# A change to a kernel

A Trainium2 kernel in raw Bass. Each change is traced through the code before it is run; then its result is given, and at the end why.

## The inputs

From the reference program:

~~~python
D_MODEL = 1024
BATCH = 1
SEQ = 1024
DEPTH = 1
ROPE_THETA = 10000.0
EPS = 1e-6
Q_BLOCK = 128
MLA_HEADS = 4
MLA_Q_RANK = 256
MLA_KV_RANK = 256
MLA_NOPE_DIM = 128
MLA_ROPE_DIM = 64
MLA_V_DIM = 128
DIFF_HEADS = 4
DIFF_QK_DIM = 64
DIFF_V_DIM = 2 * DIFF_QK_DIM
MIX_WIDTH = MLA_HEADS * MLA_V_DIM + DIFF_HEADS * DIFF_V_DIM
IN_SPLITS = (MLA_Q_RANK, MLA_KV_RANK, MLA_ROPE_DIM,
             DIFF_HEADS * 2 * DIFF_QK_DIM, DIFF_HEADS * 2 * DIFF_QK_DIM, DIFF_HEADS * DIFF_V_DIM)
IN_COLS = sum(IN_SPLITS)
N_GROUPS = 4
EXPERTS_PER_GROUP = 8
N_EXPERTS = N_GROUPS * EXPERTS_PER_GROUP
TOP_K = 2
D_EXPERT = 512
MOE_BLOCK = 128
CHUNK = 64
N_MIXERS = 2
CONV_WIDTH = 3
N_HEADS = 16
HEAD_DIM = D_MODEL // N_HEADS
LEFT_CHUNKS = 8
BAND = (LEFT_CHUNKS + 1) * CHUNK
MAX_REL_DIST = 256
N_REL = 2 * MAX_REL_DIST + 1
D_FF = (((8 * D_MODEL + 2) // 3 + 255) // 256) * 256
N_CONV_LAYERS = (DEPTH + N_MIXERS - 1) // N_MIXERS
N_ATTN_LAYERS = DEPTH // N_MIXERS
N_ADA = 6
def setup_inputs(seed=0):
    out = dict(first_inputs(seed))
    for name, value in second_inputs(seed + 1).items():
        if name != "x":
            out[name + "_2"] = value
    return out
def setup_inputs(seed=0):
    import zlib
    import numpy as np
    out = dict(_drawn_inputs(seed))
    spreads = {}
    factors = {'norm1_g': 8.0,
     'q_a_norm_g': 8.0,
     'w_q_up': 2.856,
     'kv_a_norm_g': 8.0,
     'lambda_q1': 8.0,
     'lambda_k1': 2.744,
     'lambda_q2': 200.0,
     'lambda_k2': 2.971,
     'subln_g': 8.0,
     'norm2_g': 4.373,
     'b_router_group': 8.0,
     'b_router_expert': 8.0,
     'norm_gains_2': 3.707}
    for name, (base, spread) in spreads.items():
        noise = np.random.default_rng([zlib.crc32(name.encode()), seed]).standard_normal(out[name].shape)
        drawn = base * np.exp(spread * noise) if base else spread * noise
        out[name] = __import__('jax').numpy.asarray(drawn.astype(out[name].dtype))
    for name, factor in factors.items():
        out[name] = (out[name] * factor).astype(out[name].dtype)
    return out
~~~

## The kernel

This version passes the check below. Parts that the changes do not touch are left out, as marked.

~~~python
from contextlib import ExitStack
import numpy as np
import concourse.bass as bass
from concourse import mybir
ALU = mybir.AluOpType
ACT = mybir.ActivationFunctionType
F32 = mybir.dt.float32
F32R = mybir.dt.float32r
U32 = mybir.dt.uint32
AX_X = mybir.AxisListType.X
ds = bass.ds
P = 128
# ... lines 13 to 16 left out
HALF = 512
# ... lines 18 to 20 left out
DQK = 64
QH = NOPE + ROPE
# ... lines 23 to 51 left out
def sum_rows(pe, out, acc, ones):
    for h in range(2):
        cols = slice(h * HALF, (h + 1) * HALF)
# ... lines 55 to 89 left out
def diff_attention(nc, g, a, h_t, h_at, jobs):
    scale = float(DQK) ** -0.5
# ... lines 92 to 96 left out
    with ExitStack() as ctx:
# ... lines 98 to 106 left out
        names = ("ident_in c_in lam_in rows_in rows_clear cs_in lat_w_in x_in0 x_in1 x_in2 x_in3 x_in4 x_in5 x_in6 x_in7 "
                 "sec_in0 sec_in1 sec_in2 sec_in3 sec_in4 sec_in5 sec_in6 sec_in7 c_ready sq rt inv unit_done x_turned x_copied rows_turned vec_ready "
                 "part pcol_done mod_ready affine h_high h_low lw_high lw_low lam_prod lam_sum lam_exp lam_ready")
        (ident_in, c_in, lam_in, rows_in, rows_clear, cs_in, lat_w_in, x_in0, x_in1, x_in2, x_in3, x_in4, x_in5, x_in6, x_in7,
         sec_in0, sec_in1, sec_in2, sec_in3, sec_in4, sec_in5, sec_in6, sec_in7, c_ready, sq, rt, inv, unit_done, x_turned, x_copied, rows_turned,
# ... lines 112 to 115 left out
        def sb(name, shape, dt=F32):
            return ctx.enter_context(nc.sbuf_tensor("ad_" + name, shape, dt))
# ... lines 118 to 134 left out
        pt = [sb(f"pt{j}", [P, NT, HALF], F32R) for j in range(2)]
        oo = sb("oo", [P, HALF])
# ... lines 137 to 146 left out
        po = ctx.enter_context(nc.psum_tensor("ad_po", [P, HALF], F32))
        pj = ctx.enter_context(nc.psum_tensor("ad_pj", [P, HALF], F32))
# ... lines 149 to 182 left out
        halves = (slice(0, HALF), slice(HALF, T))
# ... lines 184 to 197 left out
        with nc.Block(no_gpsimd_drain=True) as block:
# ... lines 199 to 244 left out
            def _(sp):
# ... lines 246 to 261 left out
                sp.dma_start(g.ident[:], a["const_ident"]).then_inc(ident_in, 16)
# ... lines 263 to 279 left out
                sp.wait_ge(unit_done, NT)
# ... lines 281 to 309 left out
            def _(pe):
# ... lines 311 to 318 left out
                def turn_x(n):
                    pe.wait_ge(unit_done, n + 1)
                    if n >= 2:
                        pe.wait_ge(x_copied, n - 1)
                    for k in range(KD):
                        o = pe.transpose(ps[:, n % 2, k * P:(k + 1) * P], x_rows[:, n, k * P:(k + 1) * P], g.ident[:])
# ... lines 325 to 385 left out
                def turn(s):
# ... lines 387 to 391 left out
                    for n in range(NT):
                        o = pe.transpose(ptr[:, n, :], e0[s % 2][:, n * P:(n + 1) * P], g.ident[:])
                    o.then_inc(turned, 1)
                def turn_v(h):
                    pe.wait_ge(pj_out, 2 * (3 * h + 2) + 2)
                    pe.wait_ge(pt_low, NT * h + 1)
                    for n in range(NT):
                        o = pe.transpose(ptr[:, n, :], raw[2][:, n * P:(n + 1) * P], g.ident[:])
# ... lines 400 to 428 left out
                for n in range(NT):
                    turn_x(n)
                    if n == 4:
                        pe.wait_ge(rows_in, 16 * 9)
                        for q in range(2):
                            o = pe.transpose(rows_t[:, q, :], vrow[:, q, :], g.ident[:])
# ... lines 435 to 465 left out
            def _(act):
# ... lines 467 to 478 left out
                def latent_root(j):
                    act.wait_ge(ssq, j + 1)
                    act.activation(lroot[j], pss, ACT.Sqrt, bias=g.eps[:], scale=1.0 / QR).then_inc(rooted, 1)
# ... lines 482 to 498 left out
                def exponent(s, m):
# ... lines 500 to 505 left out
                    act.activation(e0[b][:] if m == 0 else e1[:], ps[:, m, :], ACT.Exp, bias=nm[:, b, m:m + 1], scale=scale,
                                   accum_out=sm[:, b, m:m + 1]).then_inc(expd, 1)
                def normalise(s):
                    b = s % 2
                    act.wait_ge(combined, s + 1)
                    act.activation(e0[b][:], e0[b][:], ACT.Copy, scale=ri[:, b, 0:1]).then_inc(probs, 1)
# ... lines 512 to 527 left out
                def square(n):
# ... lines 529 to 533 left out
                    act.activation(root[:, n:n + 1], ssx[:, n:n + 1], ACT.Sqrt, bias=g.eps[:], scale=1.0 / D).then_inc(rt, 1)
                def scale_x(n):
                    act.wait_ge(inv, n + 1)
                    act.activation(x_rows[:, n, :], x_rows[:, n, :], ACT.Copy, scale=rstd[:, n:n + 1]).then_inc(unit_done, 1)
# ... lines 538 to 649 left out
            def _(dve):
# ... lines 651 to 713 left out
                def find_max(s, m):
# ... lines 715 to 718 left out
                    dve.tensor_scalar(nm[:, b, m:m + 1], mx[:, b, m:m + 1], -scale, None, ALU.mult).then_inc(nmax, 1)
# ... lines 720 to 913 left out
def mla_attention(nc, g, a, finished, jobs):
    scale = float(QH) ** -0.5
# ... lines 916 to 929 left out
    with ExitStack() as ctx:
# ... lines 931 to 936 left out
        def sb(name, shape, dt=F32):
            return ctx.enter_context(nc.sbuf_tensor("am_" + name, shape, dt))
# ... lines 939 to 948 left out
        pt = [sb(f"pt{j}", [P, NT, HALF], F32R) for j in range(2)]
# ... lines 950 to 956 left out
        po = ctx.enter_context(nc.psum_tensor("am_po", [P, HALF], F32))
        pj = ctx.enter_context(nc.psum_tensor("am_pj", [P, HALF], F32))
        assert nc.sbuf_base <= f.at
        halves = (slice(0, HALF), slice(HALF, T))
# ... lines 961 to 964 left out
        with nc.Block(no_gpsimd_drain=True) as block:
# ... lines 966 to 1020 left out
            def _(pe):
# ... lines 1022 to 1032 left out
                def turn_v(h, hf):
                    pj_free(place["t", h, hf])
                    pe.wait_ge(pj_out, place["v", h, 1] + 1)
                    for n in range(4):
                        o = pe.transpose(pj[:, n * P:(n + 1) * P], vraw[:, hf * HALF + n * P:hf * HALF + (n + 1) * P], g.ident[:])
# ... lines 1038 to 1059 left out
                def turn(s):
# ... lines 1061 to 1063 left out
                    for n in range(NT):
                        o = pe.transpose(ptr[:, n, :], e[s % 2][:, n * P:(n + 1) * P], g.ident[:])
# ... lines 1066 to 1098 left out
            def _(act):
# ... lines 1100 to 1131 left out
                def exponent(s):
# ... lines 1133 to 1136 left out
                    act.activation(e[b][:], ps[:, b, :], ACT.Exp, bias=nm[:, b:b + 1], scale=scale, accum_out=sm[:, b:b + 1]).then_inc(expd, 1)
                def weight(s):
                    b = s % 2
                    act.wait_ge(summed, s + 1)
                    act.activation(e[b][:], e[b][:], ACT.Copy, scale=ri[:, b:b + 1]).then_inc(probs, 1)
# ... lines 1142 to 1171 left out
            def _(dve):
# ... lines 1173 to 1200 left out
                def find_max(s):
# ... lines 1202 to 1205 left out
                    dve.tensor_scalar(nm[:, b:b + 1], mx[:, b:b + 1], -scale, None, ALU.mult).then_inc(nmax, 1)
# ... lines 1207 to 1244 left out
def attention_out(nc, g, a, mix_b, consts, load_router, w_in, b_in, jobs):
    with ExitStack() as ctx:
# ... lines 1247 to 1254 left out
        def sb(name, shape, dt=F32):
            return ctx.enter_context(nc.sbuf_tensor("po_" + name, shape, dt))
# ... lines 1257 to 1276 left out
        halves = (slice(0, HALF), slice(HALF, D))
# ... lines 1278 to 1281 left out
        with nc.Block(no_gpsimd_drain=True) as block:
# ... lines 1283 to 1323 left out
            def _(pe):
# ... lines 1325 to 1352 left out
                def turn(n):
# ... lines 1354 to 1358 left out
                    for k in range(KD):
                        o = pe.transpose(turn_at(n)[:, k * P:(k + 1) * P], hrow[:, n % 2, k * P:(k + 1) * P], g.ident[:])
# ... lines 1361 to 1405 left out
            def _(act):
# ... lines 1407 to 1417 left out
                def square_root(h):
# ... lines 1419 to 1421 left out
                    act.activation(root[:, h % 2, :], spot, ACT.Sqrt, bias=g.eps[:], scale=1.0 / P).then_inc(rooted, 1)
# ... lines 1423 to 1428 left out
                def square_x(n):
# ... lines 1430 to 1436 left out
                    act.activation(rs[:, 1, n:n + 1], rs[:, 0, n:n + 1], ACT.Sqrt, bias=g.eps[:], scale=1.0 / D).then_inc(x_root, 1)
# ... lines 1438 to 1594 left out
def router_constants(nc, where, a, w_in, b_in, c_in):
    def sb(name, shape):
        return where.enter_context(nc.sbuf_tensor("r_" + name, shape, F32, side="right"))
# ... lines 1598 to 1608 left out
def route(nc, g, a, consts, c_in):
    with ExitStack() as ctx:
        step, ex, prefix, done, gated, spread, table, known, listed, owners, owned = sems(nc, g, "r_step r_ex r_prefix r_done r_gated r_spread r_table r_known r_listed "
                                                                                             "r_owners r_owned")
        def sb(name, shape, dt=F32):
            return ctx.enter_context(nc.sbuf_tensor("r_" + name, shape, dt))
# ... lines 1615 to 1651 left out
        pp = ctx.enter_context(nc.psum_tensor("r_pp", [P, HALF], F32))
        pn = ctx.enter_context(nc.psum_tensor("r_pn", [P, HALF], F32))
        prt = ctx.enter_context(nc.psum_tensor("r_prt", [P, MAX_BLOCKS], F32))
        pow_ = ctx.enter_context(nc.psum_tensor("r_pow", [P, HALF], F32))
        NE = NT * EXPERTS
        with nc.Block(no_gpsimd_drain=True) as block:
            @block.tensor
            def _(pe):
# ... lines 1660 to 1667 left out
                pe.matmul(pow_[0:1, 0:P], owner[:], g.ident[:], start=True, stop=True).then_inc(owned, 1)
# ... lines 1669 to 1787 left out
def experts(nc, g, a, finished, ahead, load_conv):
    PIECES, RAW, CUT = 12, E_RAW, 6
    with ExitStack() as ctx:
# ... lines 1791 to 1795 left out
        def sb(name, shape, dt=F32):
            return ctx.enter_context(nc.sbuf_tensor("e_" + name, shape, dt))
# ... lines 1798 to 1807 left out
        py = ctx.enter_context(nc.psum_tensor("e_py", [P, D], F32))
# ... lines 1809 to 1820 left out
        with nc.Block(no_gpsimd_drain=True) as block:
# ... lines 1822 to 1872 left out
            def _(pe):
                def turn_x(b, r):
                    pe.wait_ge(got[b], 16 * r)
                    by_residue = xg[b][:].rearrange("p (q k) -> p k q", k=KD)
                    for k in range(KD):
                        o = pe.transpose(px[:, k, :], by_residue[:, k, :], g.ident[:])
# ... lines 1879 to 1890 left out
                def turn_a(j):
                    pe.wait_ge(act_ready, j + 1)
                    for k in range(KE):
                        o = pe.transpose(pa[:, k, :], at[:, k * P:(k + 1) * P], g.ident[:])
                    o.then_inc(a_turned, 1)
                def down(j, first, slot):
                    pe.wait_ge(a_low, j + 1)
                    pe.wait_ge(y_copied, j + 1)
                    for p in range(4):
                        pe.wait_ge(low, first + p + 1)
                        s = (slot + p) % CUT
                        for h in range(2):
                            o = three_passes(pe, py[:, h * HALF:(h + 1) * HALF], [x[:, p, :] for x in att], [x[:, s, h, :] for x in w],
# ... lines 1904 to 1993 left out
                def a_leading(j):
                    act.wait_ge(a_turned, j + 1)
                    act.activation(att[0][:], pa[:], ACT.Copy).then_inc(a_high, 1)
                def store_y(j, b):
                    act.wait_ge(y_copied, j + 2)
                    act.dma_start(y_rows[ds(j, 1)].squeeze(0), yo[:, b, :]).then_inc(y_out[b], 16)
                def step(j, b):
                    for p in range(2):
                        leading(PIECES * j + 4 + p, 4 + p, j + 1)
                    silu(j)
                    for p in range(2, 4):
                        leading(PIECES * j + 4 + p, 4 + p, j + 1)
                    leading_gu(j + 1, (0, 1))
                    x_leading(j + 1)
                    leading_gu(j + 1, (2, 3, 4, 5))
                    a_leading(j)
                    leading_gu(j + 1, (6, 7))
                    store_y(j - 1, b)
                m = last_pair(act)
                act.sem_inc(y_out0, 16)
                act.sem_inc(y_out1, 16)
                leading_gu(0, (0, 1))
                x_leading(0)
                leading_gu(0, range(2, 8))
                silu(0)
                leading_gu(1, (0, 1))
                x_leading(1)
                leading_gu(1, (2, 3, 4, 5))
                a_leading(0)
                leading_gu(1, (6, 7))
                with act.Fori(0, m) as i:
                    step(2 * i + 1, 0)
                    step(2 * i + 2, 1)
                j = 2 * m + 1
                for p in range(2):
                    leading(PIECES * j + 4 + p, 4 + p, j + 1)
                silu(j)
                for p in range(2, 4):
                    leading(PIECES * j + 4 + p, 4 + p, j + 1)
                for p in range(4):
                    leading(PIECES * j + 8 + p, 8 + p, j + 1)
                a_leading(j)
                store_y(2 * m, 0)
                store_y(2 * m + 1, 1)
                for b in range(2):
                    act.wait_ge(y_out[b], 16 * m + 32)
                    act.sem_inc(all_done, 1)
def combine_conv(nc, g, a, finished, conv_first, conv_in, x_in, acc_in, parts, acc, fg, h_t, room, y_t, y, o_in, jobs):
    with ExitStack() as ctx:
        names = ("sums col_out ab x_out rows_in0 rows_in1 rows_in2 rows_in3 first added x_sq x_root x_inv normed n_sq n_root n_inv "
                 "unit_done turned full_done h_high h_low "
                 "asked raw_in0 raw_in1 raw_in2 high low used c_out u_done t1 t2 t3 freed y_high y_low halo "
                 "part_in0 part_in1 step sec_ps sec_out")
        (sums, col_out, ab, x_out, rows_in0, rows_in1, rows_in2, rows_in3, first, added, x_sq, x_root, x_inv, normed, n_sq,
         n_root, n_inv, unit_done, turned, full_done, h_high, h_low,
         asked, raw_in0, raw_in1, raw_in2, high, low, used, c_out, u_done, t1, t2, t3, freed, y_high, y_low, halo,
         part_in0, part_in1, step, sec_ps, sec_out) = sems(nc, g, " ".join("s_" + s for s in names.split()))
        raw_in, part_in = (raw_in0, raw_in1, raw_in2), (part_in0, part_in1)
        rows_in = (rows_in0, rows_in1, rows_in2, rows_in3)
        def sb(name, shape, dt=F32):
            return ctx.enter_context(nc.sbuf_tensor("s_" + name, shape, dt))
        accs = (acc, sb("macc", [P, D]))
        o_early_at = nc.sbuf_base
        raw = sb("raw", [P, 3, KD, P])
        o_early = nc.alloc_sbuf_tensor_at("out_w_early", [P, 3, D], F32, offset=o_early_at)
        w = [sb(f"w{j}", [P, 3, KD, P], F32R) for j in range(2)]
        full_at = nc.sbuf_base
        cc = sb("cc", [P, T])
        full = nc.alloc_sbuf_tensor_at("s_full", [P, 2, HALF], F32, offset=full_at)
        u = sb("u", [P, T + 2])
        t = nc.alloc_sbuf_tensor_at("s_t", [P, 2, T], F32, offset=g.gate_at)
        ss = sb("ss", [P, 6, NT])
        ps = [ctx.enter_context(nc.psum_tensor(f"s_ps{i}", [P, 1, T], F32)) for i in range(3)]
        pm = ctx.enter_context(nc.psum_tensor("s_pm", [P, D], F32))
        pieces = PIECE * len(jobs)
        to = [(g.gate2[:, 0, :], True), (g.mod2[:, 1, 0:KD], False), (g.mod2[:, 1, KD:], False), (g.gate2[:, 1, :], True)]
        w_v = a["conv_w_in_2"][0].rearrange("(k p) (s n) -> p k s n", p=P, s=3)
        cw = g.col["conv_w"]
        order = CONV_ORDER
        halves = (slice(0, HALF), slice(HALF, T))
# ... lines 2074 to 2082 stand in the diff
        with nc.Block(no_gpsimd_drain=True) as block:
            @block.sync
            def _(sp):
                for n in range(NT):
                    sp.wait_ge(normed, n + 1)
                    sp.dma_start(g.x_dram[n * P:(n + 1) * P, :], g.x[:, n, :]).then_inc(x_out, 16)
                with sp.Fori(1, KD) as f:
                    for j, s in enumerate(order):
                        sp.wait_ge(low, 3 * f + j + 1)
                        sp.sem_inc(asked, 1)
                        sp.dma_start(raw[:, j], w_v[:, :, s, ds(f * P, P)]).then_inc(raw_in[j], 16)
                for k in range(3):
                    sp.wait_ge(low, 3 * KD + k + 1)
                    sp.dma_start(o_early[:, k, :], a["conv_w_out_2"][0][k * P:(k + 1) * P, :]).then_inc(o_in[k], 16)
                sp.wait_ge(x_out, 16 * NT)
            @block.gpsimd
            def _(pool):
                for n in range(NT):
                    if n >= 4:
                        pool.wait_ge(added, n - 3)
                    for s in range(2):
                        pool.indirect_dma_start(y[:, n % 4, s, :], None, g.y_dram,
                                                bass.IndirectOffsetOnAxis(ap=g.dest[:, s, n:n + 1], axis=0)).then_inc(rows_in[n % 4], 16)
                nc.clear_and_free_semaphores(finished)
                pool.wait_ge(normed, NT)
                pool.wait_ge(sums, 2)
                for t in range(2):
                    load_piece(pool, jobs[0], t, parts[:, t, :], part_in[t])
                for t in range(2, pieces):
                    pool.wait_ge(step, t - 1)
                    load_piece(pool, jobs[t // PIECE], t % PIECE, parts[:, t % 2, :], part_in[t % 2])
            @block.tensor
            def _(pe):
                def turn(c):
                    half, k = c // KD, c % KD
                    if c >= (KD + 2 if half else 5):
                        pe.wait_ge(full_done, c - (1 if half else 4))
                    for q in range(4):
# ... lines 2121 to 2127 stand in the diff
                                     k == 0, k == KD - 1)
                    if h == 1 and k == KD - 1:
                        o.then_inc(used, 1)
                def first_products(h, k):
                    pe.wait_ge(h_low, KD * h + k + 1)
                    for j in range(3):
                        first_product(h, j, k)
                def product(f, j, h):
                    pe.wait_ge(low, 3 * f + j + 4)
                    if j == 0:
                        pe.wait_ge(c_out, f + 1)
                    elif j == 1:
                        pe.wait_ge(u_done, f + 1)
                    else:
                        pe.wait_ge(freed, f + 1)
                    for k in range(KD):
                        o = three_passes(pe, ps[j][:, 0, halves[h]], [x[:, j, k, :] for x in w], [x[:, k, halves[h]] for x in h_t],
                                         k == 0, k == KD - 1)
                    if h == 1:
                        o.then_inc(used, 1)
                def section(i):
                    pe.wait_ge(step, PIECE * (i + 1))
                    if i:
                        pe.wait_ge(sec_out, i)
                    (sum_rows if to[i][1] else sum_columns)(pe, pm, accs[i % 2], g.ones).then_inc(sec_ps, 1)
                pe.sem_inc(used, 3)
                pe.wait_ge(acc_in, 48)
                for i in range(2):
                    sum_columns(pe, ps[2][:, 0, i * KD:(i + 1) * KD], parts[:, i, :], g.ones).then_inc(sums, 1)
                for c in range(5):
                    turn(c)
                pe.wait_ge(col_out, 1)
                pe.wait_ge(low, 6)
                for k in range(KD - 1):
                    first_products(0, k)
                    if k + 5 < KD:
                        turn(k + 5)
                turn(KD)
                turn(KD + 1)
                first_products(0, KD - 1)
                turn(KD + 2)
                turn(KD + 3)
                for k in range(4):
                    first_products(1, k)
                    turn(KD + 4 + k)
                pe.wait_ge(h_low, 2 * KD)
                for j in range(3):
                    for k in range(4, KD):
                        first_product(1, j, k)
                for f in range(1, KD):
                    for j in range(3):
                        if (f, j) in ((3, 1), (5, 1), (7, 1)):
                            section(f // 2 - 1)
                        if (f, j) == (7, 2):
                            section(3)
                        product(f, j, 0)
                        product(f, j, 1)
            @block.scalar
            def _(act):
                act.sem_inc(c_out, 1)
                def leading(f, j):
                    if f:
                        act.wait_ge(raw_in[j], 16 * f)
                    else:
                        act.wait_ge(conv_in, 48)
                    act.wait_ge(used, 3 * f + j + 1)
                    act.activation(w[0][:, j], raw_at(f, j), ACT.Copy).then_inc(high, 1)
                def square_sum(n):
                    act.wait_ge(added, n + 1)
                    if n:
                        act.wait_ge(x_sq, n)
                    act.activation(t[:, 0, :], g.x[:, n, :], ACT.Square, accum_out=ss[:, 0, n:n + 1]).then_inc(x_sq, 1)
                    act.wait_ge(x_sq, n + 1)
                    act.activation(ss[:, 1, n:n + 1], ss[:, 0, n:n + 1], ACT.Sqrt, bias=g.eps[:], scale=1.0 / D).then_inc(x_root, 1)
                def square_normed(n):
                    act.wait_ge(normed, n + 1)
                    if n:
                        act.wait_ge(n_sq, n)
                    act.activation(t[:, 1, :], g.x[:, n, :], ACT.Square, accum_out=ss[:, 3, n:n + 1]).then_inc(n_sq, 1)
                    act.wait_ge(n_sq, n + 1)
# ... lines 2208 to 2214 stand in the diff
                    if c == 0:
                        act.wait_ge(ab, 1)
                    if c >= 2:
                        act.wait_ge(h_low, c - 1)
                    act.activation(full[:, c % 2, :], turned_at(c), ACT.Identity, bias=g.b_col[:, k:k + 1],
                                   scale=g.a_col[:, k:k + 1]).then_inc(full_done, 1)
                def columns():
                    act.wait_ge(sums, 2)
                    act.activation(g.mod2[:, 0, :], ps[2][:, 0, 0:2 * KD], ACT.Copy).then_inc(col_out, 1)
                def chunk(f, last):
                    act.wait_ge(used, 3 * f + 4)
                    act.wait_ge(u_done, f + 1)
                    act.activation(cc[:], ps[0][:, 0, :], ACT.Copy).then_inc(c_out, 1)
                    if not last:
                        for j in range(3):
                            leading(f + 1, j)
                def section(i):
                    act.wait_ge(sec_ps, i + 1)
                    act.activation(to[i][0], pm[:, 0:(D if to[i][1] else KD)], ACT.Copy).then_inc(sec_out, 1)
                for j in range(3):
                    leading(0, j)
                columns()
                square_sum(0)
                square_sum(1)
                square_normed(0)
                square_sum(2)
                square_normed(1)
                scaled(0)
                square_sum(3)
                square_normed(2)
                scaled(1)
                square_normed(3)
                scaled(2)
                square_sum(4)
                scaled(3)
                affine(0)
                affine(1)
                square_sum(5)
                square_normed(4)
                affine(2)
                scaled(4)
                affine(3)
                square_sum(6)
                square_normed(5)
                affine(4)
                scaled(5)
                affine(5)
                square_sum(7)
                square_normed(6)
                affine(6)
                scaled(6)
                affine(7)
                square_normed(7)
                scaled(7)
                for c in range(KD, 2 * KD):
                    affine(c)
                for f in range(KD):
                    chunk(f, f == KD - 1)
                    if f in (3, 5, 7):
                        section(f // 2 - 1)
                section(3)
            @block.vector
            def _(dve):
                dve.sem_inc(low, 3)
                dve.sem_inc(u_done, 1)
                dve.sem_inc(freed, 1)
                dve.memset(u[:, 0:2], 0.0).then_inc(halo, 1)
                dve.wait_ge(halo, 1)
                def rest(f, j):
                    dve.wait_ge(high, 3 * f + j + 1)
                    dve.tensor_tensor(w[1][:, j], raw_at(f, j), w[0][:, j].bitcast(F32), ALU.subtract).then_inc(low, 1)
                def add(n):
                    dve.wait_ge(rows_in[n % 4], 32 * (n // 4 + 1))
                    if n == 0:
                        dve.wait_ge(x_in, 16)
                    dve.scalar_tensor_tensor(out=g.x[:, n, :], in0=y[:, n % 4, 0, :], scalar=g.wt[:, 0, n:n + 1], in1=g.x[:, n, :],
                                             op0=ALU.mult, op1=ALU.add).then_inc(first, 1)
                    dve.wait_ge(first, n + 1)
                    dve.scalar_tensor_tensor(out=g.x[:, n, :], in0=y[:, n % 4, 1, :], scalar=g.wt[:, 1, n:n + 1], in1=g.x[:, n, :],
                                             op0=ALU.mult, op1=ALU.add).then_inc(added, 1)
                def norm(n):
                    dve.wait_ge(x_root, n + 1)
                    dve.reciprocal(ss[:, 2, n:n + 1], ss[:, 1, n:n + 1]).then_inc(x_inv, 1)
                    dve.wait_ge(x_inv, n + 1)
                    dve.scalar_tensor_tensor(out=g.x[:, n, :], in0=g.x[:, n, :], scalar=ss[:, 2, n:n + 1], in1=fg[:],
                                             op0=ALU.mult, op1=ALU.mult).then_inc(normed, 1)
                def inverse(n):
                    dve.wait_ge(n_root, n + 1)
                    dve.reciprocal(ss[:, 5, n:n + 1], ss[:, 4, n:n + 1]).then_inc(n_inv, 1)
# ... lines 2304 to 2398 left out
def conv_out_ffn(nc, g, a, y_t, y_at, o_in, o_early, out):
# ... lines 2400 to 2405 left out
    with ExitStack() as ctx:
        names = ("raw_in0 raw_in1 raw_in2 raw_in3 gain_in gg o_high o_low xr_in0 xr_in1 xr_in2 xr_in3 xs_out0 xs_out1 xs_out2 xs_out3 "
                 "done squared rooted inv scaled added xsq xroot xinv unit_done turned h_done ab "
                 "w_in0 w_in1 high low used b_high b_low t_made silu p1_out u2_done c11_done x_done u3_done c22_done c12_done c21_done "
                 "s_made s11 s12 acted")
        (raw_in0, raw_in1, raw_in2, raw_in3, gain_in, gg, o_high, o_low, xr_in0, xr_in1, xr_in2, xr_in3, xs_out0, xs_out1, xs_out2, xs_out3,
         done, squared, rooted, inv, scaled, added, xsq, xroot, xinv, unit_done, turned, h_done, ab,
# ... lines 2413 to 2432 left out
        unit = ctx.enter_context(nc.sbuf_tensor("w_unit", [P, D], F32))
# ... lines 2434 to 2437 left out
        ss = ctx.enter_context(nc.sbuf_tensor("w_ss", [P, 12, NT], F32))
# ... lines 2439 to 2443 left out
        lo_half, hi_half = slice(0, HALF), slice(HALF, T)
# ... lines 2445 to 2461 left out
        quadrant = HF * HALF * 4
        ring_at = raw_at - 2 * 7 * KH * P * 4
        a11 = at("a11", [P, HF, HALF], y_at[1])
        b_raw = at("b_raw", [P, B_RAW, HALF], y_at[1] + quadrant)
        a12 = at("a12", [P, HF, HALF], ring_at)
        a22 = at("a22", [P, HF, HALF], ring_at + quadrant)
        a21 = at("a21", [P, HF, HALF], y_at[0])
# ... lines 2469 to 2496 left out
        ps = ctx.enter_context(nc.psum_tensor("w_ps", [P, 8, HALF], F32))
# ... lines 2498 to 2520 left out
        with nc.Block(no_gpsimd_drain=True) as block:
            @block.sync
            def _(sp):
# ... lines 2524 to 2536 left out
                for n in range(NT):
                    sp.wait_ge(added, n + 1)
                    sp.dma_start(x_v[n], xr[n % 4]).then_inc(xs_out[n % 4], 16)
                    if n + 4 < NT:
                        sp.wait_ge(xs_out[n % 4], 16)
                        sp.wait_ge(unit_done, n + 1)
# ... lines 2543 to 2622 left out
            def _(pe):
                def out_part(n, k, c, stop_at=KD - 1):
                    return three_passes(pe, tile_ps(n)[:, c, :], [v[:, k, n * P:(n + 1) * P] for v in y_t],
                                        [v[:, k, c * HALF:(c + 1) * HALF] for v in wo], k == 0, k == KD - 1)
                def turn(n):
                    pe.wait_ge(unit_done, n + 1)
                    if n:
                        pe.wait_ge(h_done, n)
                    for k in range(KD):
                        o = pe.transpose(ps[:, 6 + k // 4, (k % 4) * P:(k % 4 + 1) * P], unit[:, k * P:(k + 1) * P], g.ident[:])
# ... lines 2633 to 2720 left out
            def _(act):
# ... lines 2722 to 2727 left out
                def square(n):
# ... lines 2729 to 2735 left out
                    act.activation(unit[:].rearrange("p (c n) -> p c n", c=2), tile_ps(n), ACT.Square, accum_out=ss[:, 0, n:n + 1]).then_inc(squared, 1)
                    act.wait_ge(squared, n + 1)
                    act.activation(ss[:, 1, n:n + 1], ss[:, 0, n:n + 1], ACT.Sqrt, bias=g.eps[:], scale=1.0 / D).then_inc(rooted, 1)
                def x_square(n):
# ... lines 2740 to 2742 left out
                    to = tile_ps(n) if n else unit[:].rearrange("p (c n) -> p c n", c=2)
                    act.activation(to, xr[n % 4].rearrange("p (c n) -> p c n", c=2), ACT.Square, accum_out=ss[:, 3, n:n + 1]).then_inc(xsq, 1)
                    act.wait_ge(xsq, n + 1)
                    act.activation(ss[:, 4, n:n + 1], ss[:, 3, n:n + 1], ACT.Sqrt, bias=g.eps[:], scale=1.0 / D).then_inc(xroot, 1)
                def scale(n):
# ... lines 2748 to 2750 left out
                    act.activation(unit[:], xr[n % 4], ACT.Copy, scale=ss[:, 5, n:n + 1]).then_inc(unit_done, 1)
                def affine(n):
# ... lines 2753 to 2755 left out
                    for k in range(KD):
                        o = act.activation(h[:, k, n * P:(n + 1) * P], ps[:, 6 + k // 4, (k % 4) * P:(k % 4 + 1) * P], ACT.Identity,
                                           bias=g.b_col[:, k:k + 1], scale=g.a_col[:, k:k + 1])
# ... lines 2759 to 2805 left out
                scale(0)
# ... lines 2807 to 2809 left out
                scale(1)
# ... lines 2811 to 2813 left out
                scale(2)
                square(4)
                affine(2)
                scale(3)
                x_square(4)
                affine(3)
                scale(4)
# ... lines 2821 to 2825 left out
                scale(5)
# ... lines 2827 to 2829 left out
                scale(6)
# ... lines 2831 to 2835 left out
                scale(7)
# ... lines 2837 to 2897 left out
                def keep_first(m):
# ... lines 2899 to 2901 left out
                    act.activation(c_lo[:, m, HALF:], ps[:, m_bank(0, m), :], ACT.Copy).then_inc(m1_out, 1)
                def root(n):
                    act.wait_ge(sq2, n + 1)
                    if n < NH:
                        act.activation(ss[:, 7, n:n + 1], ss[:, 6, n:n + 1], ACT.Sqrt, bias=g.eps[:], scale=1.0 / D).then_inc(root2, 1)
                    else:
                        act.wait_ge(half_ready, n - NH + 1)
                        act.activation(ss[:, 7, n:n + 1], ss[:, 6, n:n + 1], ACT.Sqrt, bias=ss[:, 10, n:n + 1], scale=1.0 / D).then_inc(root2, 1)
                def square_row(m):
# ... lines 2911 to 2913 left out
                    act.activation(junk, c_lo[:, m, :].rearrange("p (c n) -> p c n", c=2), ACT.Square, accum_out=ss[:, 6, m:m + 1]).then_inc(sq2, 1)
                    root(m)
                def square_half(m):
# ... lines 2917 to 2921 left out
                    act.activation(junk[:, 0, :], c_hi[:, m, HALF:], ACT.Square, accum_out=ss[:, 9, NH + m:NH + m + 1]).then_inc(sq_half, 1)
                def square_rest(m):
# ... lines 2924 to 2929 left out
                    act.activation(junk[:, 0, :], c_hi[:, m, lo_half], ACT.Square, accum_out=ss[:, 6, n:n + 1]).then_inc(sq2, 1)
# ... lines 2931 to 2949 left out
            def _(dve):
# ... lines 2951 to 2953 left out
                def evict(n):
                    dve.wait_ge(rooted, n + 1)
                    dve.reciprocal(ss[:, 2, n:n + 1], ss[:, 1, n:n + 1]).then_inc(inv, 1)
                    dve.wait_ge(inv, n + 1)
                    dve.scalar_tensor_tensor(out=term[:].rearrange("p (c n) -> p c n", c=2), in0=tile_ps(n), scalar=ss[:, 2, n:n + 1],
# ... lines 2959 to 2962 left out
                def inverse(n):
                    dve.wait_ge(xroot, n + 1)
                    dve.reciprocal(ss[:, 5, n:n + 1], ss[:, 4, n:n + 1]).then_inc(xinv, 1)
# ... lines 2966 to 3050 left out
                dve.wait_ge(unit_done, 7)
# ... lines 3052 to 3064 left out
                dve.wait_ge(unit_done, NT)
# ... lines 3066 to 3174 left out
                def out_scale(n):
                    c = (c_lo, c_hi)[n // NH][:, n % NH, :].rearrange("p (c n) -> p c n", c=2)
                    dve.wait_ge(root2, n + 1)
                    dve.reciprocal(ss[:, 8, n:n + 1], ss[:, 7, n:n + 1]).then_inc(inv2, 1)
                    dve.wait_ge(inv2, n + 1)
                    dve.scalar_tensor_tensor(out=c, in0=c, scalar=ss[:, 8, n:n + 1], in1=gr2, op0=ALU.mult, op1=ALU.mult).then_inc(scaled2, 1)
# ... lines 3181 to 3186 left out
                def half_bias(m):
                    n = NH + m
                    dve.wait_ge(sq_half, m + 1)
                    dve.tensor_scalar(ss[:, 10, n:n + 1], ss[:, 9, n:n + 1], 1.0 / D, EPS, ALU.mult, ALU.add).then_inc(half_ready, 1)
# ... lines 3191 to 3224 left out
def build(nc, a, out, stop=None):
    g = Program()
    with ExitStack() as ctx:
        g.sems = []
        def sb(name, shape, dt=F32):
            return ctx.enter_context(nc.sbuf_tensor(name, shape, dt))
        g.ident = sb("ident", [P, P])
# ... lines 3232 to 3238 left out
        g.ss = sb("ss", [P, NT])
# ... lines 3240 to 3252 left out
        def pair(where, name, chunks):
            return [where.enter_context(nc.sbuf_tensor(f"{name}{j}", [P, chunks, T], F32R)) for j in range(2)]
# ... lines 3255 to 3283 left out
        with ExitStack() as first:
# ... lines 3285 to 3322 left out
            def load_conv(sp):
                w_v = a["conv_w_in_2"][0].rearrange("(k p) (s n) -> p k s n", p=P, s=3)
                for j, s in enumerate(CONV_ORDER):
                    sp.dma_start(conv_first[:, :, HALF + j * P:HALF + (j + 1) * P], w_v[:, :, s, 0:P]).then_inc(conv_in, 16)
# ... lines 3327 to 3334 left out
            room = nc.alloc_sbuf_tensor_at("h2_room", [P, KD, T], F32, offset=h_at[1])
            with x2:
# ... lines 3337 to 3340 left out
                with hidden:
                    o_in = sems(nc, g, "out_w_in0 out_w_in1 out_w_in2")
                    o_early = combine_conv(nc, g, a, finished, conv_first, conv_in, x2_in, acc_in, parts, acc, fg, h_t, room, y_t, y_rows, o_in, second_sections[2:6])
# ... lines 3344 to 3383 left out
~~~

## The check

Each version is built for the chip and then run in the instruction-level simulator with its race detector on. The run must end, and the outputs must be finite and agree with the reference within bounds. A version can fail by a data race, a semaphore race, a deadlock, NaN or inf, wrong values, a read of memory that it has not written, or a refusal by the build. The simulator fills memory that was never written with NaN and refuses most reads of bytes that still belong to an earlier tile.

## Change 1, to the kernel above

~~~diff
--- before.py
+++ after.py
@@ -2074,9 +2074,7 @@
         def raw_at(f, j):
             return raw[:, j] if f else conv_first[:, :, HALF + j * P:HALF + (j + 1) * P]
         def unit(n):
-            if n < 4:
-                return room[:, :, HALF + n * P:HALF + (n + 1) * P]
-            return y[:, n - 4, 0, :].rearrange("p (k q) -> p k q", q=P)
+            return room[:, n, HALF:HALF + P] if n < 4 else y[:, n - 4, 0, 0:P]
         chunk_at = [pm[:, 0:HALF], pm[:, HALF:], ps[0][:, 0, HALF:], ps[1][:, 0, HALF:], ps[2][:, 0, HALF:]]
         def turned_at(c):
             return chunk_at[c % 5 if c < KD else c % 2]
@@ -2121,7 +2119,7 @@
                         n = 4 * half + q
                         if k == 0:
                             pe.wait_ge(unit_done, n + 1)
-                        o = pe.transpose(turned_at(c)[:, q * P:(q + 1) * P], unit(n)[:, k, :], g.ident[:])
+                        o = pe.matmul(turned_at(c)[:, q * P:(q + 1) * P], g.x[:, n, k * P:(k + 1) * P], unit(n), start=True, stop=True)
                     o.then_inc(turned, 1)
                 def first_product(h, j, k):
                     o = three_passes(pe, ps[j][:, 0, halves[h]], [x[:, j, k, :] for x in w], [x[:, k, halves[h]] for x in h_t],
@@ -2208,7 +2206,7 @@
                     act.activation(ss[:, 4, n:n + 1], ss[:, 3, n:n + 1], ACT.Sqrt, bias=g.eps[:], scale=1.0 / D).then_inc(n_root, 1)
                 def scaled(n):
                     act.wait_ge(n_inv, n + 1)
-                    act.activation(unit(n), g.x[:, n, :].rearrange("p (k q) -> p k q", q=P), ACT.Copy, scale=ss[:, 5, n:n + 1]).then_inc(unit_done, 1)
+                    act.activation(unit(n), g.ident[:], ACT.Copy, scale=ss[:, 5, n:n + 1]).then_inc(unit_done, 1)
                 def affine(c):
                     k = c % KD
                     act.wait_ge(turned, c + 1)
~~~

### Trace

1. Hunk one: `unit(n)` shrinks from eight [P, P] chunks to one [P, P] square, at `room[:, n, HALF:HALF + P]` for n<4 and `y[:, n - 4, 0, 0:P]` otherwise. Hunk two: in `turn`, the transpose becomes `pe.matmul` with stationary `g.x[:, n, k*P:(k+1)*P]`, moving `unit(n)`, start and stop set, same PSUM target. Hunk three: `scaled` writes `g.ident` times `ss[:, 5, n]` into `unit(n)` instead of scaled rows. No semaphore or count changes.

2. Arithmetic. A matmul gives lhsT.T @ rhs. Here lhsT[t, d] = x[t, kP+d] and rhs[t, t'] = r[t] on the diagonal, else 0. The result is out[d, t'] = x[t', kP+d]·r[t'], [128, 128]. The old path gave the transpose of x·r, the same value. The ACT scale is per partition, so row t of the identity gets r[t]: right axis. Zeros times finite x stay zero.

3. Precision. All operands of the old transpose were paired with the fp32 `g.ident`. The new product is plain fp32, with one nonzero term per output, and `pe.matmul(pow_[0:1, 0:P], owner[:], g.ident[:], ...)` already uses an fp32 identity matmul. No F32R rounding enters. The difference is rounding size.

4. Does PE read `g.x` after its last write? `norm(n)` writes it and increments `normed`; `square_normed(n)` waits `normed >= n+1`; later on ACT comes the root, then DVE `inverse` raises `n_inv`, and `scaled(n)` raises `unit_done`. PE waits `unit_done >= n+1` at k=0. For c=0, q=0..3 the waits are 1..4; for c=8 they are 5..8. At k>0 the same queue has already passed them. The chain covers the g.x write transitively.

5. Does anything overwrite `g.x` while PE still reads it, up to turn(15)? The visible writers are `add` and `norm` only, both before `unit_done`. The sync DMA only reads. The `h_t` writes of half 0 were never ordered behind the x_dram store of rows 4-7, so the passing layout cannot place them there. `y_t` is built after the f=0 products, and `used` for f=0 is raised at h=1, k=7, behind every turn on PE. Part of the DVE body is left out, but that order protects it.

6. Does ACT see `g.ident` loaded? Its DMA is in the first block. In this block PE raises `sums`, and `columns()` waits `sums >= 2` before `scaled(0)`. PE had used the identity in earlier blocks, so that edge orders ACT behind it.

7. Scratch in `room`, which shares the address of the low half of the hidden tensor. Units 0..3 sit in chunks 0..3, columns 512..639, inside the old footprint. Half 0 low parts write columns 0..511: no overlap. Half 1 low parts write columns 512..1023 of chunk 0 first, after `affine(8)`, which waits `turned >= 9`. That is after turn(7), the last reader of units 0..3. Holds for n=3, chunk 3 as well.

8. Scratch in `y`. Slot n-4 for n=4: gather 4 fills it, `add(4)` reads it, then norm, root and inverse precede `scaled(4)`. For n=7, slot 3 goes likewise. No gather follows n=7. The read is exactly the 128 columns written, so nothing unwritten is touched.

9. PSUM. Each turn writes four 128-column pieces into one 2 KiB bank. The Trainium skill's PSUM page says a first_mm write clears bits, not data, over its bank, so the earlier pieces survive. Is an accumulating group open in that bank? Half 0 turns use c%5: pm0, pm1, and the upper banks of ps0..ps2; first_products(0) use the lower banks. Half 1 turns use c%2, only pm, while first_products(1) use the upper ps banks. `section` uses pm only from f=3. No open group shares a bank.

10. PSUM reuse and progress. turn(5) waits `full_done >= 1`, turn(10) waits 9, turn(15) waits 14: unchanged, as are all increments on the last of four matmuls. No new wait can close a cycle.

11. Legality. Stationary is 128x128, moving 128 columns, both in SBUF starting at partition 0, output fp32 in PSUM. ACT writes fp32 SBUF from [P, P] with a [P, 1] scale: shapes match.

12. Forecast: a pass. The riskiest new access is PE reading `g.x`, closed by `pe.wait_ge(unit_done, n + 1)` behind the `normed` chain; a small doubt stays over left-out lines.

Verdict before the run: it passes the check (chance of passing: 91 in 100).

### Result

The version passed the check. It also gave the right result on a Trainium2 chip.

## Why change 1 passed

A near version failed with a data race:

~~~text
RaceCondition: Single-core race (core 0)
WRITE(h2_1) without proper synchronization with prior op READ(h2_room_9116) which is PE instruction #6156, but this WRITE is only synchronized with PE instructions through #6146.
Prior Instruction I-9503 :  PE Matmult wait:S[s_full_done]>=12 out=[dt.float32@s_pm_set+512:[[1024, 128], [1, 128]]] in=[dt.float32@h2_room_9116_set+4608:[[8192, 128], [1, 128]], dt.float32@x2_rows_set+4736:[[8192, 128], [1, 128]]] start_tensor_calc=True stop_tensor_calc=True tile_size=(128, 128) tile_position=(0, 0) 
[cut]
~~~

From that version to this one:

~~~diff
--- before.py
+++ after.py
@@ -2075,5 +2075,5 @@
             return raw[:, j] if f else conv_first[:, :, HALF + j * P:HALF + (j + 1) * P]
         def unit(n):
-            return room[:, n, HALF:HALF + P]
+            return room[:, n, HALF:HALF + P] if n < 4 else y[:, n - 4, 0, 0:P]
         chunk_at = [pm[:, 0:HALF], pm[:, HALF:], ps[0][:, 0, HALF:], ps[1][:, 0, HALF:], ps[2][:, 0, HALF:]]
         def turned_at(c):
~~~

The change folds the per-row scale into a diagonal. `scaled(n)` writes the identity times r into `unit(n)`, and `pe.matmul(..., g.x[:, n, k * P:(k + 1) * P], unit(n), ...)` gives x[t', kP+d]·r[t'], the scaled transpose. `unit_done` orders both operands.

The risky point is where the squares live. `room` lies at `h_at[1]`, the memory that the message calls `h2_1`. Units 0 to 3 are last read by `turn(7)`. Half 1 overwrites their columns only after `affine(8)`, which needs `turned` at 9. Units 4 to 7 are read on every turn from 8 to 15, so they cannot all stay there. `else y[:, n - 4, 0, 0:P]` moves them into gather slots that no later gather fills.

The near version kept all eight in `room`. Its PE read has offset 4608 = 4·1024 + 512, unit 4. The other operand, at 4736, is row block 4, k = 5. With the wait `s_full_done>=12` this is `turn(13)`. The write to `h2_1` is likely the low part of half 1, chunk 4, columns 512 to 1023. That chunk depends only on `turned` at 13, raised by `turn(12)`, so nothing holds it behind `turn(13)`. The writer's own lines are left out. The deciding rule, that a write must be ordered behind the last reader, comes from the message; the lifetimes come from the code.

The trace in hindsight. The forecast was right. Steps 7 and 8 decided it: units 0 to 3 die at `turn(7)`, before half 1 writes their columns, and units 4 to 7 use slots with no later gather. Steps 5 and 7 rest on left-out lines: the building of `y_t` and the low-part writes. Step 5's "the passing layout cannot place them there" is an inference from the earlier version's pass rather than from printed addresses. The simulator pass settles the ordering in this version's simulated run, and the correct chip run separately supports the fp32 product of step 3.

To carry over. When scaled rows are replaced by one diagonal square per row block that every turn of a half rereads, check each square's last read against the first write to the memory it borrows, separately for each half.
